# A change to a kernel

A Trainium2 kernel in Tile for eight cores. Each change is traced through the code before it is run; then its result is given, and at the end why.

## The reference

~~~python
import jax, jax.numpy as jnp
from jax import lax
import numpy as np
D_MODEL = 1024
BATCH = 1
SEQ = 512
DEPTH = 2
N_META = 16
BLOCK_Q = 128
N_HEADS_SB = 8
N_HEADS_FOX = 8
HEAD_DIM = D_MODEL // (N_HEADS_SB + N_HEADS_FOX)
D_SB = N_HEADS_SB * HEAD_DIM
D_FOX = N_HEADS_FOX * HEAD_DIM
D_IN_ATTN = 3 * D_SB + 3 * D_FOX + N_HEADS_FOX
D_FF = 2816
POOL_WINDOWS = (2, 4, 8, 16)
N_POOL_GROUPS = len(POOL_WINDOWS)
POOL_GROUP = D_MODEL // N_POOL_GROUPS
RMS_EPS = 1e-6
N_EVEN = (DEPTH + 1) // 2
N_ODD = DEPTH // 2
kernel_name = "hybrid_stickbreak_fox_pool_macaron"
def rms_norm(x, g):
    xf = x.astype(jnp.float32)
    y = xf * lax.rsqrt(jnp.mean(xf * xf, axis=-1, keepdims=True) + RMS_EPS)
    return (y * g.astype(jnp.float32)).astype(x.dtype)
def swiglu(h, w_in, w_out):
    u = h @ w_in
    gate, up = u[..., :D_FF], u[..., D_FF:]
    return (jax.nn.silu(gate) * up) @ w_out
def attn_mixer(h, w_in, b_f, w_out):
    B, L, _ = h.shape
    proj = h @ w_in
    offs = np.cumsum([0, D_SB, D_SB, D_SB, D_FOX, D_FOX, D_FOX])
    def heads(i, n):
        t = proj[..., offs[i]:offs[i + 1]]
        return t.reshape(B, L, n, HEAD_DIM).transpose(0, 2, 1, 3)
    qa, ka, va = heads(0, N_HEADS_SB), heads(1, N_HEADS_SB), heads(2, N_HEADS_SB)
    qb, kb, vb = heads(3, N_HEADS_FOX), heads(4, N_HEADS_FOX), heads(5, N_HEADS_FOX)
    f_logit = proj[..., offs[6]:]
    log_f = jax.nn.log_sigmoid(f_logit.astype(jnp.float32) + b_f.astype(jnp.float32))
    c = jnp.cumsum(log_f, axis=1).transpose(0, 2, 1)
    scale = HEAD_DIM ** -0.5
    starts = [0] + list(range(N_META, L, BLOCK_Q))
    ends = starts[1:] + [L]
    out_sb, out_fox = [], []
    for q0, q1 in zip(starts, ends):
        tpos = jnp.arange(q0, q1)[:, None]
        spos = jnp.arange(q1)[None, :]
        strict = spos < tpos
        causal = spos <= tpos
        z = jnp.einsum('bhqd,bhkd->bhqk', qa[:, :, q0:q1], ka[:, :, :q1]).astype(jnp.float32) * scale
        log_not = jnp.where(strict, jax.nn.log_sigmoid(-z), 0.0)
        rest = lax.cumsum(log_not, axis=3, reverse=True) - log_not
        a_w = jnp.where(strict, jnp.exp(jax.nn.log_sigmoid(z) + rest), 0.0)
        out_sb.append(jnp.einsum('bhqk,bhkd->bhqd', a_w.astype(va.dtype), va[:, :, :q1]))
        s = jnp.einsum('bhqd,bhkd->bhqk', qb[:, :, q0:q1], kb[:, :, :q1]).astype(jnp.float32) * scale
        s = s + c[:, :, q0:q1, None] - c[:, :, None, :q1]
        p = jax.nn.softmax(jnp.where(causal, s, -jnp.inf), axis=-1)
        out_fox.append(jnp.einsum('bhqk,bhkd->bhqd', p.astype(vb.dtype), vb[:, :, :q1]))
    o_sb = jnp.concatenate(out_sb, axis=2).transpose(0, 2, 1, 3).reshape(B, L, D_SB)
    o_fox = jnp.concatenate(out_fox, axis=2).transpose(0, 2, 1, 3).reshape(B, L, D_FOX)
    return jnp.concatenate([o_sb, o_fox], axis=-1) @ w_out
def pool_mixer(h, w_pool, scale):
    B, L, _ = h.shape
    hf = h.astype(jnp.float32).reshape(B, L, N_POOL_GROUPS, POOL_GROUP)
    cs0 = jnp.concatenate([jnp.zeros((B, 1, N_POOL_GROUPS, POOL_GROUP), jnp.float32),
                           jnp.cumsum(hf, axis=1)], axis=1)
    t = jnp.arange(L)
    pooled = []
    for g, w in enumerate(POOL_WINDOWS):
        cg = cs0[:, :, g]
        upper = cg[:, 1:]
        lower = jnp.concatenate([jnp.zeros((B, w - 1, POOL_GROUP), jnp.float32),
                                 cg[:, :L - w + 1]], axis=1)
        cnt = jnp.minimum(t + 1, w).astype(jnp.float32)[None, :, None]
        pooled.append((upper - lower) / cnt - hf[:, :, g])
    p = jnp.stack(pooled, axis=2).astype(h.dtype)
    y = jnp.einsum('blgc,gcd->blgd', p, w_pool).reshape(B, L, D_MODEL)
    return y * scale
def setup_float32(seed: int = 0) -> dict:
    key = jax.random.key(0)
    ks = jax.random.split(key, 20)
    f32 = jnp.float32
    nrm = lambda k, shp, s: jax.random.normal(k, shp, f32) * s
    return {
        "x": nrm(ks[0], (BATCH, SEQ, D_MODEL), 1.0),
        "meta_tokens": nrm(ks[1], (N_META, D_MODEL), 1.0),
        "g_ffn1": 1.0 + nrm(ks[2], (DEPTH, D_MODEL), 0.02),
        "w_ffn1_in": nrm(ks[3], (DEPTH, D_MODEL, 2 * D_FF), D_MODEL ** -0.5),
        "w_ffn1_out": nrm(ks[4], (DEPTH, D_FF, D_MODEL), D_FF ** -0.5),
        "g_mix": 1.0 + nrm(ks[5], (DEPTH, D_MODEL), 0.02),
        "g_ffn2": 1.0 + nrm(ks[6], (DEPTH, D_MODEL), 0.02),
        "w_ffn2_in": nrm(ks[7], (DEPTH, D_MODEL, 2 * D_FF), D_MODEL ** -0.5),
        "w_ffn2_out": nrm(ks[8], (DEPTH, D_FF, D_MODEL), D_FF ** -0.5),
        "w_attn_in": nrm(ks[9], (N_EVEN, D_MODEL, D_IN_ATTN), D_MODEL ** -0.5),
        "b_forget": 2.0 + nrm(ks[10], (N_EVEN, N_HEADS_FOX), 0.1),
        "w_attn_out": nrm(ks[11], (N_EVEN, D_SB + D_FOX, D_MODEL), (D_SB + D_FOX) ** -0.5),
        "w_pool": nrm(ks[12], (N_ODD, N_POOL_GROUPS, POOL_GROUP, POOL_GROUP), POOL_GROUP ** -0.5),
        "pool_scale": 1.0 + nrm(ks[13], (N_ODD, D_MODEL), 0.02),
        "g_final": 1.0 + nrm(ks[14], (D_MODEL,), 0.02),
    }
def reference_float32(x, meta_tokens, g_ffn1, w_ffn1_in, w_ffn1_out, g_mix, g_ffn2,
              w_ffn2_in, w_ffn2_out, w_attn_in, b_forget, w_attn_out,
              w_pool, pool_scale, g_final):
    B = x.shape[0]
    meta = jnp.broadcast_to(meta_tokens[None].astype(x.dtype), (B, N_META, D_MODEL))
    h = jnp.concatenate([meta, x], axis=1)
    for layer in range(DEPTH):
        h = h + 0.5 * swiglu(rms_norm(h, g_ffn1[layer]), w_ffn1_in[layer], w_ffn1_out[layer])
        u = rms_norm(h, g_mix[layer])
        i = layer // 2
        if layer % 2 == 0:
            h = h + attn_mixer(u, w_attn_in[i], b_forget[i], w_attn_out[i])
        else:
            h = h + pool_mixer(u, w_pool[i], pool_scale[i])
        h = h + 0.5 * swiglu(rms_norm(h, g_ffn2[layer]), w_ffn2_in[layer], w_ffn2_out[layer])
    return rms_norm(h, g_final)[:, N_META:]
_drawn_inputs = setup_float32
def setup_float32(seed=0):
    import zlib
    import numpy as np
    out = dict(_drawn_inputs(seed))
    spreads = {}
    factors = {'g_ffn1': 4.646,
     'g_mix': 3.177,
     'g_ffn2': 5.957,
     'b_forget': 49.592,
     'pool_scale': 18.685,
     'g_final': 8.22}
    for name, (base, spread) in spreads.items():
        noise = np.random.default_rng([zlib.crc32(name.encode()), seed]).standard_normal(out[name].shape)
        drawn = base * np.exp(spread * noise) if base else spread * noise
        out[name] = __import__('jax').numpy.asarray(drawn.astype(out[name].dtype))
    for name, factor in factors.items():
        out[name] = (out[name] * factor).astype(out[name].dtype)
    return out
def setup_inputs():
    return {k: jnp.asarray(v).astype(jnp.bfloat16) for k, v in setup_float32(0).items()}
def reference(**inputs):
    out = reference_float32(**{k: v.astype(jnp.float32) for k, v in inputs.items()})
    return jax.tree.map(lambda v: v.astype(jnp.bfloat16), out)
~~~

## The kernel

This version passes the check below. Parts that the changes do not touch are left out, as marked.

~~~python
from concourse import mybir
import concourse.bass as bass
G8 = [list(range(8))]
ACT = mybir.ActivationFunctionType
ALU = mybir.AluOpType
AX = mybir.AxisListType
BF = mybir.dt.bfloat16
F32 = mybir.dt.float32
TH = 264
OWN = 33
HALO = 15
EXT = OWN + HALO
# ... lines 13 to 18 stand in the diff
        "w_ffn1_out": (None, c8, None),
        "w_ffn2_out": (None, c8, None),
    }
class K:
    def __init__(self, tc, ins, outs):
        self.tc, self.nc, self.ins, self.out = tc, tc.nc, ins, outs[0]
        self.alt = 0
    def pt(self, shape, dt, name, tag=None):
        if tag is None:
            return self.ph.tile(shape, dt, name=name)
        return self.ph.tile(shape, dt, name=name, tag=tag, bufs=2)
    def phase(self, name):
        return self.tc.tile_pool(name=name, bufs=1, reuse_waits="tile")
# ... lines 32 to 37 stand in the diff
        pool = self.psx if aux else self.psm
        return pool.tile([128, n], dt, name=name, tag="x" if aux else "m")
    def evac(self, out, in_, scale=None):
        nc = self.nc
        self.alt ^= 1
        if self.alt:
            if scale is None:
                nc.scalar.copy(out, in_)
            else:
                nc.scalar.activation(out, in_, ACT.Copy, scale=scale)
        else:
            if scale is None:
                nc.vector.tensor_copy(out, in_)
            else:
                nc.vector.tensor_scalar(out, in_, scale, None, ALU.mult)
    def consts(self):
        nc = self.nc
        self.ident = self.sb([128, 128], BF, "ident")
        self.identf = self.sb([128, 128], F32, "identf")
        self.ones = self.sb([128, 128], BF, "ones")
        self.onesf = self.sb([128, 128], F32, "onesf")
        self.mones = self.sb([128, 128], BF, "mones")
        self.mtri = self.sb([128, 128], BF, "mtri")
# ... lines 61 to 68 stand in the diff
        nc.vector.memset(zero[:], 0.0)
        nc.vector.memset(self.ones[:], 1.0)
        nc.vector.memset(self.mones[:], -1.0)
        def sel(out, in_, fill, mult, step, op, base=0):
            g.affine_select(out[:], in_[:], [[step, 128]], op, fill, base=base, channel_multiplier=mult)
        sel(self.ident, zero, 1.0, 1, -1, ALU.not_equal)
        sel(self.identf, zero, 1.0, 1, -1, ALU.not_equal)
        sel(self.mtri, self.mones, 0.0, 1, -1, ALU.is_ge)
        sel(self.trif, self.onesf, 0.0, -1, 1, ALU.is_ge)
        sel(self.nm_sb, zero, NEG, -1, 1, ALU.is_gt)
# ... lines 79 to 186 stand in the diff
        nc = self.nc
        n = min(128, FF - 128 * m)
        s = self.sb([128, TH], BF, f"s{key}{m}", tag="sil")
        if tanh:
            t = self.sb([128, TH], F32, f"t{key}{m}", tag="tnh")
            nc.scalar.activation(t[0:n], gp[0:n, 0:TH], ACT.Tanh, scale=0.5)
            nc.vector.scalar_tensor_tensor(s[0:n], t[0:n], 1.0, gp[0:n, 0:TH], ALU.add, ALU.mult)
# ... lines 194 to 266 stand in the diff
            (recv,) = cc.sems
# ... lines 268 to 302 stand in the diff
    def qkv(self, h, hn):
        nc, wa = self.nc, self.wa
        out = []
        for k in range(2):
            p = self.ps(f"qk{h}{k}")
            for c in range(8):
                nc.tensor.matmul(p[:, 0:TH], wa[:, c, 128 * k:128 * k + 128], hn[:, :, c, :], start=c == 0, stop=c == 7)
            t = self.pt([128, TH], BF, f"qkT{h}{k}")
            self.evac(t[:], p[:, 0:TH], 0.125 if k == 0 else None)
            out.append(t)
        hc = self.pt([128, 8, TH], BF, f"hc{h}")
        for lo, eng in ((0, nc.vector), (5, nc.gpsimd)):
            hi = 5 if lo == 0 else 8
            eng.tensor_copy(hc[:, lo:hi, :].rearrange("p c (r j) -> p c r j", j=OWN), hn[:, :, lo:hi, :].rearrange("p r c j -> p c r j"))
        v = self.pt([128, 3, 128], BF, f"v{h}")
        fl = self.pt([128, 3], F32, f"fl{h}")
        nc.vector.memset(fl[:], 0.0)
        for i, (a, b) in enumerate(CH):
# ... lines 321 to 357 left out
    def attn(self, hq, hn):
# ... lines 359 to 373 left out
        for hk, i, s0, n in chunks:
            p, t0, W = zmm("z", hk, i, s0, n, True)
            sp = self.pt([128, TH], BF, f"sp{hq}{hk}{i}")
# ... lines 377 to 413 left out
        def fox2(i):
            _, t0, n, mx, pr = fx[i]
# ... lines 416 to 452 left out
        o = self.ps(f"ofx{hq}", aux=True)
        ch = [(hk, i, (b - a) * OWN, a * OWN if hk == hq else 0) for hk in range(hq + 1) for i, (a, b) in enumerate(CH)]
        for x, (hk, i, n, t0) in enumerate(ch):
            nc.tensor.matmul(o[64:128, t0:TH], self.v[hk][0:n, i, 64:128], pT[0:n, 3 * hk + i, t0:TH], start=x == 0, stop=x == nch - 1, skip_group_check=True)
        nc.vector.tensor_copy(self.oT[hq][64:128], o[64:128, 0:TH])
    def o_exchange(self, h):
        nc = self.nc
        ob = self.sb([128, 8, OWN], BF, f"ob{h}")
        with self.tc.collective(replica_groups=G8, shared_outs=[ob[:]], sems=1) as cc:
            (recv,) = cc.sems
            inc = cc.remote_dma_broadcast_einops(ob[:], self.oT[h][:].rearrange("p (s j) -> p s j", j=OWN), remote_sem=recv, rearrange="R p S f -> S p R f")
            cc.wait_inc(recv, inc, acquire=[ob[:]])
        self.ob[h] = ob
    def oproj(self, h):
        nc = self.nc
        ob = self.ob[h]
        p = self.ps(f"op{h}")
        for f in range(8):
# ... lines 471 to 491 stand in the diff
            w = float(2 << g)
            for k in range(2):
                nc.vector.tensor_scalar(self.rc[0][:, 2 * g + k, :], t1[:], w, None, ALU.min)
            nc.vector.memset(self.rc[1][:, 2 * g:2 * g + 2, :], 1.0 / w)
# ... lines 496 to 526 stand in the diff
        s16 = self.pt([128, 2, EXT], F32, f"s16{h}", tag="s16")
        def add(o, i, sh):
            lo = 2 * sh - 1
            nc.vector.tensor_tensor(o[:, :, lo:EXT], i[:, :, lo:EXT], i[:, :, lo - sh:EXT - sh], ALU.add)
        add(s2, u[:], 1)
        add(s4, s2[:, 2:8], 2)
        add(s8, s4[:, 2:6], 4)
        add(s16, s8[:, 2:4], 8)
        pm = self.pt([128, 8, OWN], F32, f"pm{h}", tag="pm")
        for g, s in enumerate((s2, s4, s8, s16)):
            nc.vector.tensor_tensor(pm[:, 2 * g:2 * g + 2], s[:, 0:2, HALO:EXT], self.rc[h][:, 2 * g:2 * g + 2], ALU.mult)
        pb = self.pt([128, 8, OWN], BF, f"pb{h}", tag="pb")
        nc.vector.tensor_tensor(pb[:], pm[:], u[:, :, HALO:EXT], ALU.subtract)
        p = self.ps(f"py{h}")
        for c in range(8):
            g, mo = c // 2, c % 2
            for k in range(2):
                nc.tensor.matmul(p[:, OWN * c:OWN * c + OWN], self.wp[:, g, k, 128 * mo:128 * mo + 128], pb[:, 2 * g + k, :], start=k == 0, stop=k == 1)
# ... lines 545 to 554 stand in the diff
        ft = self.sb([OWN, 1024], BF, f"ft{h}")
        self.evac(ft[:], p[0:OWN, :])
        e = self.pt([OWN, 8, 1024], BF, f"fe{h}")
        with self.tc.collective(replica_groups=G8, shared_outs=[e[:]], sems=1) as cc:
            (recv,) = cc.sems
            inc = cc.remote_dma_broadcast_einops(e[:], ft[:], remote_sem=recv, repeat="R p f -> S p R f")
            cc.wait_inc(recv, inc, acquire=[e[:]])
        o = self.out[0]
        if h == 0:
            nc.sync.dma_start(out=o[0:17], in_=e[16:33, 0, :])
            nc.sync.dma_start(out=o[17:248].rearrange("(r j) d -> j r d", j=OWN), in_=e[:, 1:8, :])
# ... lines 566 to 588 stand in the diff
        hn = self.hn[h]
        return lambda c: hn[:, :, c, :]
    def run(self):
        nc, tc = self.nc, self.tc
        E = mybir.EngineType
# ... lines 594 to 677 stand in the diff
~~~

## The check

Each version is built for the chip and then run in the instruction-level simulator with its race detector on. The run must end, and the outputs must be finite and agree with the reference within bounds. A version can fail by a data race, a semaphore race, a deadlock, NaN or inf, wrong values, a read of memory that it has not written, or a refusal by the build. The simulator fills memory that was never written with NaN and refuses most reads of bytes that still belong to an earlier tile. Tile gives a tile its slot at its first write; tiles of one tag take their slots in the order in which the code first writes them, while other ready work may be reordered; a deadlock over slots is found when the kernel is built.

## Change 1, to the kernel above

~~~diff
--- before.py
+++ after.py
@@ -13,6 +13,8 @@
 FF = 352
 CH = [(0, 3), (3, 6), (6, 8)]
 NEG = -1.0e30
+EPS_HI = 134 / 2.0 ** 27
+EPS_LO = 1.0e-6 - EPS_HI
 def input_shard_spec():
     c8 = ("core_a", "core_b", "hbm")
     return {
@@ -32,6 +34,8 @@
     def sb(self, shape, dt, name, tag=None, bufs=None):
         if tag is None:
             return self.one.tile(shape, dt, name=name)
+        if shape[-1] in (EXT, 8 * HALO, TH + HALO):
+            return self.ph.tile(shape, dt, name=name, tag=tag, bufs=2)
         return self.rot.tile(shape, dt, name=name, tag=tag)
     def ps(self, name, dt=F32, aux=False):
         n = 512 if dt == F32 else 1024
@@ -61,8 +65,11 @@
         self.trif = self.sb([128, 128], F32, "trif")
         self.nm_sb = self.sb([128, 128], BF, "nm_sb")
         self.nm_fx = self.sb([128, 128], BF, "nm_fx")
-        self.mhalf = self.sb([128, EXT], F32, "mhalf")
-        nc.vector.memset(self.mhalf[:], -0.5)
+        self.oinv = self.sb([128, 128], BF, "oinv")
+        nc.vector.memset(self.oinv[:], 1.0 / 1024.0)
+        self.eps = self.sb([1, 2, EXT], BF, "eps")
+        nc.vector.memset(self.eps[:, 0, :], EPS_HI)
+        nc.vector.memset(self.eps[:, 1, :], EPS_LO)
         zero = self.sb([128, 128], F32, "zero")
         g = nc.gpsimd
         nc.vector.memset(self.onesf[:], 1.0)
@@ -79,108 +86,99 @@
         sel(self.nm_fx, zero, NEG, 1, -1, ALU.is_ge)
     def load_vectors(self):
         nc, ins = self.nc, self.ins
-        vt = self.sb([64, 128], BF, "vt")
-        vecs = [ins["g_ffn1"][0], ins["g_ffn1"][1], ins["g_mix"][0], ins["g_mix"][1],
-                ins["g_ffn2"][0], ins["g_ffn2"][1], ins["pool_scale"][0], ins["g_final"]]
-        names = ["f10", "f11", "m0", "m1", "f20", "f21", "ps", "fin"]
-        for i, v in enumerate(vecs):
-            eng = nc.gpsimd if i % 2 else nc.scalar
-            eng.dma_start(out=vt[8 * i:8 * i + 8, :], in_=v.rearrange("(c p) -> c p", p=128))
+        self.vt = vt = self.sb([64, 128], BF, "vt")
+        self.vnames = ["f10", "f11", "m0", "m1", "f20", "f21", "ps", "fin"]
+        for i, n in enumerate(("g_ffn1", "g_mix", "g_ffn2")):
+            nc.scalar.dma_start(out=vt[16 * i:16 * i + 16, :], in_=ins[n].rearrange("l (c p) -> (l c) p", p=128))
+        nc.scalar.dma_start(out=vt[48:56, :], in_=ins["pool_scale"][0].rearrange("(c p) -> c p", p=128))
+        nc.scalar.dma_start(out=vt[56:64, :], in_=ins["g_final"].rearrange("(c p) -> c p", p=128))
+    def vectors(self):
+        nc = self.nc
         pv = self.ps("pv", BF, aux=True)
-        nc.tensor.transpose(pv[:, 0:64], vt[:], self.ident[0:64, 0:64])
+        nc.tensor.transpose(pv[:, 0:64], self.vt[:], self.ident[0:64, 0:64])
         gv = self.sb([128, 64], F32, "gv")
         nc.vector.tensor_copy(gv[:], pv[:, 0:64])
-        self.g = {n: gv[:, 8 * i:8 * i + 8] for i, n in enumerate(names)}
-    def win_load(self, name, layer, tag, split=1):
-        nc = self.nc
-        w = self.wp2.tile([128, 8, 704], BF, name=tag, tag="wi")
-        src = self.ins[name][layer].rearrange("(c p) f -> p c f", p=128)
+        self.g = {n: gv[:, 8 * i:8 * i + 8] for i, n in enumerate(self.vnames)}
+    def win_load(self, name, layer, tag, split=8):
+        nc = self.nc
+        w = self.wp3.tile([128, 8, 704], BF, name=tag, tag="wi")
+        src = self.ins[name][layer].rearrange("(c p) (t f) -> p c t f", p=128, t=2)
         step = 8 // split
-        for s in range(split):
-            cs = slice(s * step, s * step + step)
-            nc.sync.dma_start(out=w[:, cs, 0:FF], in_=src[:, cs, bass.ds(self.pid * FF, FF)])
-            nc.sync.dma_start(out=w[:, cs, FF:704], in_=src[:, cs, bass.ds(self.pid * FF + 2816, FF)])
-        return w
+        out = []
+        def piece(c):
+            def go():
+                nc.sync.dma_start(out=w[:, c, :].rearrange("p (t f) -> p t f", t=2), in_=src[:, c, :, bass.ds(self.pid * FF, FF)])
+            return w[0:1, c, 0:1], go
+        return w, [piece(c) for c in range(8)]
     def wout_load(self, name, layer, tag):
         nc = self.nc
-        w = self.wp2.tile([128, 3, 1024], BF, name=tag, tag="wo")
+        w = self.wp3.tile([128, 3, 1024], BF, name=tag, tag="wo")
         src = self.ins[name][layer]
-        nc.sync.dma_start(out=w[:, 0:2, :], in_=src[0:256].rearrange("(c p) f -> p c f", p=128))
-        nc.sync.dma_start(out=w[0:96, 2, :], in_=src[256:352])
-        return w
+        def piece(m):
+            n = min(128, FF - 128 * m)
+            def go():
+                nc.sync.dma_start(out=w[0:n, m, :], in_=src[128 * m:128 * m + n])
+            return w[0:1, m, 0:1], go
+        return w, [piece(m) for m in range(3)]
+    def pump(self, n=1):
+        for _ in range(n):
+            if self.loads:
+                touch, go = self.loads.pop(0)
+                self.nc.vector.memset(touch, 0.0)
+                go()
     def start(self):
         nc, ins = self.nc, self.ins
         x, meta = ins["x"][0], ins["meta_tokens"]
-        self.xt = [self.pt([88, 1024], BF, f"xt{i}") for i in range(6)]
-        nc.sync.dma_start(out=self.xt[0][0:16, :], in_=meta[:, :])
-        nc.sync.dma_start(out=self.xt[0][16:88, :], in_=x[0:72])
-        for i in range(1, 3):
-            nc.sync.dma_start(out=self.xt[i][:], in_=x[88 * i - 16:88 * i + 72])
-    def start2(self):
-        nc, ins = self.nc, self.ins
-        x, meta = ins["x"][0], ins["meta_tokens"]
-        for i in range(3, 6):
-            nc.sync.dma_start(out=self.xt[i][:], in_=x[88 * i - 16:88 * i + 72])
-        hcat = self.dram.tile([TH, 1024], BF, name="hcat")
-        nc.gpsimd.dma_start(out=hcat[0:16], in_=meta[:, :])
-        nc.gpsimd.dma_start(out=hcat[16:TH], in_=x[0:248])
-        self.ow = [self.pt([OWN, 1024], BF, f"ow{h}") for h in range(2)]
-        nc.sync.dma_start(out=self.ow[1][:], in_=x[bass.ds(self.pid * OWN + 248, OWN)])
-        nc.sync.dma_start(out=self.ow[0][:], in_=hcat[bass.ds(self.pid * OWN, OWN)])
-    def first_norm(self, h):
-        nc = self.nc
-        hn = self.pt([128, 8, TH], BF, f"hn0_{h}")
-        xn = []
-        for i in range(3):
-            t = self.xt[3 * h + i]
-            junk = self.pt([88, 1024], BF, f"junk{i % 2}")
-            ss = self.pt([88, 1], F32, f"ss{h}{i}")
-            if i % 2 == 0:
-                nc.scalar.activation(junk[:], t[:], ACT.Square, accum_out=ss[:])
-            else:
-                nc.vector.scalar_tensor_tensor(junk[:], t[:], 1.0, t[:], ALU.mult, ALU.mult, accum_out=ss[:])
-            rs = self.pt([88, 1], F32, f"rs{h}{i}")
-            self.rstd_pow(rs[:], ss[:])
-            n = self.pt([88, 1024], BF, f"xn{h}{i}")
-            nc.vector.tensor_scalar(n[:], t[:], rs[:], None, ALU.mult)
-            xn.append(n)
-        self.hn0[h] = hn
+        self.own = [self.sb([49, 1024], BF, "ownA"), self.sb([OWN, 1024], BF, "ownB")]
+        e = self.own[0]
+        nc.scalar.dma_start(out=e[0:16], in_=meta[:, :])
+        nc.sync.dma_start(out=e[16:32], in_=x[bass.ds(((self.pid + 7) & 7) * OWN + 17, 16)])
+        nc.sync.dma_start(out=e[32:49], in_=x[bass.ds(self.pid * OWN, 17)])
+        nc.sync.dma_start(out=self.own[1][:], in_=x[bass.ds(self.pid * OWN + 248, OWN)])
+    def selector(self):
+        nc = self.nc
+        si = self.sb([49, OWN], mybir.dt.int32, "si")
+        nc.gpsimd.iota(si[:], [[-1, OWN]], base=0, channel_multiplier=1)
+        sf = self.sb([49, OWN], F32, "sf")
+        nc.vector.tensor_copy(sf[:], si[:])
+        pi = self.sb([128, 8], mybir.dt.int32, "pi")
+        nc.gpsimd.iota(pi[:], [[1, 8]], base=0, channel_multiplier=0)
+        pq = self.sb([128, 8], F32, "pq")
+        nc.vector.tensor_copy(pq[:], pi[:])
+        self.pf = self.sb([128, 1], F32, "pf")
+        nc.vector.tensor_copy(self.pf[:], pq[:, bass.ds(self.pidv, 1)])
+        off = self.sb([128, 1], F32, "off")
+        m = self.sb([128, 1], F32, "first")
+        nc.vector.tensor_scalar(m[:], self.pf[:], 1.0, -1.0, ALU.min, ALU.add)
+        dl = self.sb([64, 1], F32, "dl")
+        nc.vector.memset(dl[:], 0.0)
+        nc.vector.memset(dl[0:32], 1016.0)
+        nc.vector.memset(dl[0:16], 16.0)
+        nc.vector.tensor_scalar(off[0:49], dl[0:49], m[0:49], 16.0, ALU.mult, ALU.add)
+        self.sel = self.sb([49, OWN], BF, "sel")
+        nc.vector.tensor_scalar(self.sel[:], sf[:], off[0:49], None, ALU.is_equal)
+    def own_res(self, h):
+        nc = self.nc
+        r = self.sb([128, 8, EXT], F32, f"hres{h}")
+        p = self.ps(f"owp{h}", aux=True)
         for c in range(8):
-            p = self.ps(f"xtp{h}{c}", BF, aux=True)
-            for i in range(3):
-                nc.tensor.transpose(p[:, 88 * i:88 * i + 88], xn[i][:, 128 * c:128 * c + 128], self.ident[0:88, 0:88])
-            if c % 2:
-                nc.scalar.activation(hn[:, c, :], p[:, 0:TH], ACT.Copy, scale=self.g["f10"][:, c:c + 1])
-            else:
-                nc.vector.tensor_scalar(hn[:, c, :], p[:, 0:TH], self.g["f10"][:, c:c + 1], None, ALU.mult)
-    def own_res(self):
-        nc = self.nc
-        self.h = []
-        for h in range(2):
-            r = self.sb([128, 8, EXT], F32, f"hres{h}")
-            p = self.ps(f"owp{h}", BF, aux=True)
-            for c in range(8):
-                o = 34 * c
-                nc.tensor.transpose(p[:, o:o + OWN], self.ow[h][:, 128 * c:128 * c + 128], self.ident[0:OWN, 0:OWN])
-            nc.vector.tensor_copy(r[:, :, HALO:EXT], p[:, 0:272].rearrange("p (c j) -> p c j", j=34)[:, :, 0:OWN])
-            self.h.append(r)
-    def rstd_pow(self, out, in_):
-        nc = self.nc
-        nc.vector.tensor_scalar(out, in_, 1.0 / 1024.0, 1e-6, ALU.mult, ALU.add)
-        nc.gpsimd.tensor_tensor(out, out, self.mhalf[0:out.shape[0], 0:out.shape[1]], ALU.pow)
-    def rstd(self, key, n, in_):
+            s = self.sel[:] if h == 0 else self.ident[0:OWN, 0:OWN]
+            nc.tensor.matmul(p[:, OWN * c:OWN * c + OWN], self.own[h][:, 128 * c:128 * c + 128], s, start=True, stop=True)
+        nc.vector.tensor_copy(r[:, :, HALO:EXT], p[:, 0:TH].rearrange("p (c j) -> p c j", j=OWN))
+        self.h.append(r)
+    def warm(self, n):
+        p = self.ps("warm")
+        for _ in range(n):
+            self.nc.tensor.matmul(p[:, 0:512], self.ones[:], self.wz[:], start=True, stop=True)
+    def rstd(self, key, n, v):
         nc = self.nc
         I32 = mybir.dt.int32
-        v = self.sb([128, n], F32, f"rv{key}", tag=f"rv{n}")
-        i = self.sb([128, n], I32, f"ri{key}", tag=f"ri{n}")
         y = self.sb([128, n], F32, f"ry{key}", tag=f"ry{n}")
         t = self.sb([128, n], F32, f"rt{key}", tag=f"rt{n}")
-        nc.vector.tensor_scalar(v[:], in_, 1.0 / 1024.0, 1e-6, ALU.mult, ALU.add)
-        nc.vector.tensor_scalar(i[:], v[:].bitcast(I32), 1, None, ALU.logical_shift_right)
-        nc.vector.tensor_scalar(y[:].bitcast(I32), i[:], -1.0, float(0x5F3759DF), ALU.mult, ALU.add)
+        nc.vector.tensor_scalar(y[:].bitcast(I32), v.bitcast(I32), -0.5, float(0x5F3759DF), ALU.mult, ALU.add)
         for _ in range(2):
             nc.vector.scalar_tensor_tensor(t[:], y[:], -0.5, y[:], ALU.mult, ALU.mult)
-            nc.vector.tensor_tensor(t[:], t[:], v[:], ALU.mult)
+            nc.vector.tensor_tensor(t[:], t[:], v, ALU.mult)
             nc.vector.scalar_tensor_tensor(y[:], t[:], 1.5, y[:], ALU.add, ALU.mult)
         return y
     def glu(self, key, act, m, gp, up, tanh):
@@ -194,73 +192,79 @@
         else:
             nc.scalar.activation(s[0:n], gp[0:n, 0:TH], ACT.Silu)
         nc.vector.tensor_tensor(act[0:n, m, :], s[0:n], up[0:n, 0:TH], ALU.mult)
-    def ffn_first(self, key, hn, w, act):
-        nc = self.nc
-        ps = [(self.ps(f"g{key}{m}"), self.ps(f"u{key}{m}")) for m in range(3)]
-        for c in range(8):
-            for m in range(3):
-                n = min(128, FF - 128 * m)
-                for dst, off in zip(ps[m], (0, FF)):
+    def ffn(self, key, rhs, w, wo, ext=None, tanh=False):
+        nc = self.nc
+        lo = 0 if ext is None else HALO
+        act = self.sb([128, 3, TH + lo], BF, f"act{key}", tag=f"act{lo}")
+        if ext == 0:
+            nc.gpsimd.memset(act[:, :, 0:HALO], 0.0)
+        elif ext == 1:
+            nc.gpsimd.tensor_copy(act[0:96, :, 0:HALO], self.act0[0:96, :, TH:TH + HALO])
+            nc.gpsimd.tensor_copy(act[96:128, 0:2, 0:HALO], self.act0[96:128, 0:2, TH:TH + HALO])
+        self.act0 = act
+        for m in range(3):
+            n = min(128, FF - 128 * m)
+            gp, up = self.ps(f"g{key}{m}"), self.ps(f"u{key}{m}")
+            for dst, off in ((gp, 0), (up, FF)):
+                for c in range(8):
                     o = off + 128 * m
-                    nc.tensor.matmul(dst[0:n, 0:TH], w[:, c, o:o + n], hn[:, c, :], start=c == 0, stop=c == 7)
-        for m in range(3):
-            self.glu(key, act, m, ps[m][0], ps[m][1], False)
-    def ffn(self, key, rhs, w, wo, ext=None, tanh=False, first=None):
-        nc = self.nc
-        act = self.sb([128, 3, TH], BF, f"act{key}", tag="act")
-        if first is not None:
-            self.ffn_first(key, first, w, act)
+                    nc.tensor.matmul(dst[0:n, 0:TH], w[:, c, o:o + n], rhs(c), start=c == 0, stop=c == 7)
+                if off == 0:
+                    yield
+            self.glu(key, act[:, :, lo:TH + lo], m, gp, up, tanh)
             yield
-        else:
-            for m in range(3):
-                n = min(128, FF - 128 * m)
-                gp, up = self.ps(f"g{key}{m}"), self.ps(f"u{key}{m}")
-                for dst, off in ((gp, 0), (up, FF)):
-                    for c in range(8):
-                        o = off + 128 * m
-                        nc.tensor.matmul(dst[0:n, 0:TH], w[:, c, o:o + n], rhs(c), start=c == 0, stop=c == 7)
-                    if off == 0:
-                        yield
-                self.glu(key, act, m, gp, up, tanh)
-                yield
-        if ext is None:
-            P = self.sb([128, 8, 8, OWN], BF, f"P{key}", tag="P")
-            off = 0
-        else:
-            P = ext
-            off = HALO
-        self.P[key] = P
+        w_ = OWN + lo
+        self.P[key] = P = [self.sb([128, 8, 4, w_], BF, f"P{key}{k}", tag=f"P{k}{w_}") for k in range(2)]
         for f in range(8):
             op = self.ps(f"o{key}{f}")
             for m in range(3):
                 n = min(128, FF - 128 * m)
-                nc.tensor.matmul(op[:, 0:TH], wo[0:n, m, 128 * f:128 * f + 128], act[0:n, m, :], start=m == 0, stop=m == 2)
-            self.evac(P[:, :, f, off:off + OWN], op[:, 0:TH].rearrange("p (r j) -> p r j", j=OWN), 0.25 if tanh else 0.5)
+                nc.tensor.matmul(op[:, 0:TH + lo], wo[0:n, m, 128 * f:128 * f + 128], act[0:n, m, :], start=m == 0, stop=m == 2)
+            a = op[:, 0:TH + lo]
+            src = bass.AP(a.tensor, a.offset, [a.ap[0], [OWN, 8], [1, w_]])
+            self.evac(P[f // 4][:, :, f % 4, :], src, 0.25 if tanh else 0.5)
+            if f == 3:
+                self.Q[key] = [self.reduce(key + "0", P[0], w_)]
+            if f == 7:
+                self.Q[key].append(self.reduce(key + "1", P[1], w_))
             yield
     def reduce(self, key, P, n):
-        q = self.sb([128, 8 * n], BF, f"q{key}", tag=f"q{n}")
+        q = self.sb([128, 4 * n], BF, f"q{key}", tag=f"q{key[-1]}{n}")
         src = P[:].rearrange("p s c j -> p s (c j)")
         with self.tc.collective(replica_groups=G8, shared_outs=[q[:]], shared_ins=[P[:]], sems=1) as cc:
             (recv,) = cc.sems
             inc = cc.remote_dma_broadcast_einops(q[:], src, remote_sem=recv, reduce="R p S f -> S p f", op=ALU.add)
             cc.wait_inc(recv, inc, acquire=[q[:]], acquire_for_writing=[P[:]])
         return q[:].rearrange("p (c j) -> p c j", j=n)
-    def norm_rstd(self, key, h, lo):
+    def mean_start(self, key, n):
+        nc = self.nc
+        sp = self.ps(f"ssp{key}", aux=True)
+        for e in range(2):
+            nc.tensor.matmul(sp[:, 0:n], self.ones[0:1, :], self.eps[0:1, e, 0:n], start=e == 0, stop=False, skip_group_check=True)
+        return sp
+    def absorb(self, key, h, Q, g, lo):
         nc = self.nc
         n = EXT - lo
         sq = self.sb([128, 8, n], BF, f"sq{key}", tag=f"sq{n}")
-        nc.scalar.activation(sq[:], h[:, :, lo:EXT], ACT.Square)
-        sp = self.ps(f"ssp{key}", aux=True)
+        hg = self.sb([128, 8, n], F32, f"hg{key}", tag=f"hg{n}")
+        for k in range(2):
+            c = slice(4 * k, 4 * k + 4)
+            if Q is not None:
+                nc.vector.tensor_tensor(h[:, c, lo:EXT], h[:, c, lo:EXT], Q[k], ALU.add)
+            nc.scalar.activation(sq[:, c], h[:, c, lo:EXT], ACT.Square)
+        nc.vector.tensor_tensor(hg[:], h[:, :, lo:EXT], g.unsqueeze(2).to_broadcast([128, 8, n]), ALU.mult)
+        return sq, hg
+    def normed(self, key, sq, hg, out):
+        nc = self.nc
+        n = sq.shape[2]
+        sp = self.mean_start(key, n)
         for c in range(8):
-            nc.tensor.matmul(sp[:, 0:n], self.ones[:], sq[:, c, :], start=c == 0, stop=c == 7)
-        return self.rstd(key, n, sp[:, 0:n])
+            nc.tensor.matmul(sp[:, 0:n], self.oinv[:], sq[:, c, :], start=False, stop=c == 7, skip_group_check=True)
+        rs = self.rstd(key, n, sp[:, 0:n])
+        nc.vector.tensor_tensor(out, hg[:], rs[:].unsqueeze(1).to_broadcast([128, 8, n]), ALU.mult)
     def norm(self, key, h, g, lo, out):
-        nc = self.nc
-        n = EXT - lo
-        hg = self.sb([128, 8, n], F32, f"hg{key}", tag=f"hg{n}")
-        nc.vector.tensor_tensor(hg[:], h[:, :, lo:EXT], g.unsqueeze(2).to_broadcast([128, 8, n]), ALU.mult)
-        rs = self.norm_rstd(key, h, lo)
-        nc.vector.tensor_tensor(out, hg[:], rs[:].unsqueeze(1).to_broadcast([128, 8, n]), ALU.mult)
+        sq, hg = self.absorb(key, h, None, g, lo)
+        self.normed(key, sq, hg, out)
     def gather(self, key, mine, n, tag="hn"):
         e = self.sb([128, 8, n], BF, f"e{key}", tag=f"{tag}{n}")
         with self.tc.collective(replica_groups=G8, shared_outs=[e[:]], sems=1) as cc:
@@ -268,35 +272,49 @@
             inc = cc.remote_dma_broadcast_einops(e[:], mine, remote_sem=recv, repeat="R p f -> S p R f")
             cc.wait_inc(recv, inc, acquire=[e[:]])
         return e
-    def norm_gather(self, key, h, g, halo=False):
-        nc = self.nc
-        n = 8 * OWN + (8 * HALO if halo else 0)
-        mine = self.sb([128, n], BF, f"mine{key}", tag=f"mine{n}")
-        self.norm(key, h, g, HALO, mine[:, 0:8 * OWN].rearrange("p (c j) -> p c j", j=OWN))
+    def norm_gather(self, key, h, g, pre=None, halo=False):
+        nc = self.nc
+        n = 8 * OWN
+        sq, hg = pre or self.absorb(key, h, None, g, HALO)
+        mine = self.sb([128, n], BF, f"mine{key}", tag="mine")
+        self.normed(key, sq, hg, mine[:].rearrange("p (c j) -> p c j", j=OWN))
+        e = self.gather(key, mine[:], n)
         if halo:
-            nc.gpsimd.tensor_copy(mine[:, 8 * OWN:n].rearrange("p (c j) -> p c j", j=HALO), h[:, :, EXT - HALO:EXT])
-        e = self.gather(key, mine[:], n)
-        v = e[:, :, 0:8 * OWN].rearrange("p r (c j) -> p r c j", j=OWN)
-        return e, v
+            hm = self.sb([128, 8 * HALO], BF, f"hm{key}", tag="hm")
+            nc.vector.tensor_copy(hm[:].rearrange("p (c j) -> p c j", j=HALO), h[:, :, EXT - HALO:EXT])
+            self.es[key[-1]] = self.gather("h" + key, hm[:], 8 * HALO, tag="eh")
+        return e[:].rearrange("p r (c j) -> p r c j", j=OWN)
     def upd(self, h, q, lo):
         self.nc.vector.tensor_tensor(h[:, :, lo:EXT], h[:, :, lo:EXT], q, ALU.add)
     def attn_weights(self):
         nc = self.nc
         src = self.ins["w_attn_in"][0].rearrange("(c p) f -> p c f", p=128)
-        wa = self.sb([128, 8, 385], BF, "wa")
-        for k, b in enumerate((0, 1536, 512, 2048, 1024, 2560)):
-            nc.sync.dma_start(out=wa[:, :, 64 * k:64 * k + 64], in_=src[:, :, bass.ds(self.pid * 64 + b, 64)])
-        nc.sync.dma_start(out=wa[:, :, 384:385], in_=src[:, :, bass.ds(self.pid + 3072, 1)])
-        self.wa = wa
-        wo = self.sb([128, 8, 1024], BF, "wo")
+        self.wa = wa = self.sb([128, 8, 385], BF, "wa")
+        def piece(k, b, n, m):
+            def go():
+                nc.sync.dma_start(out=wa[:, :, k:k + n], in_=src[:, :, bass.ds(self.pid * m + b, n)])
+            return wa[0:1, 0, k:k + 1], go
+        out = [piece(64 * k, b, 64, 64) for k, b in enumerate((0, 1536, 512, 2048, 1024, 2560))]
+        out.append(piece(384, 3072, 1, 1))
+        return out
+    def attn_wo(self):
+        nc = self.nc
+        self.wo = wo = self.sb([128, 8, 1024], BF, "wo")
         so = self.ins["w_attn_out"][0]
-        nc.sync.dma_start(out=wo[0:64], in_=so[0:512].rearrange("(r p) f -> p r f", p=64))
-        nc.sync.dma_start(out=wo[64:128], in_=so[512:1024].rearrange("(r p) f -> p r f", p=64))
-        self.wo = wo
-        bfb = self.sb([128, 1], BF, "bfb")
-        nc.sync.dma_start(out=bfb[:], in_=self.ins["b_forget"][0:1, bass.ds(self.pid, 1)].to_broadcast([128, 1]))
+        def piece(k, r):
+            def go():
+                a = 512 * k + 64 * r
+                nc.sync.dma_start(out=wo[64 * k:64 * k + 64, r:r + 2], in_=so[a:a + 128].rearrange("(r p) f -> p r f", p=64))
+            return wo[64 * k:64 * k + 1, r, 0:1], go
+        return [piece(k, r) for k in range(2) for r in range(0, 8, 2)]
+    def attn_bias(self):
+        nc = self.nc
+        self.bfb = self.sb([128, 1], BF, "bfb")
+        nc.sync.dma_start(out=self.bfb[:], in_=self.ins["b_forget"][0:1, bass.ds(self.pid, 1)].to_broadcast([128, 1]))
+    def attn_setup(self):
+        nc = self.nc
         self.bf = self.sb([128, 1], F32, "bf")
-        nc.vector.tensor_copy(self.bf[:], bfb[:])
+        nc.vector.tensor_copy(self.bf[:], self.bfb[:])
         self.valid = self.sb([128, 3], F32, "valid")
         nc.vector.memset(self.valid[:], 1.0)
         nc.gpsimd.affine_select(self.valid[:, 2:3], self.valid[:, 2:3], [[0, 1]], ALU.is_gt, 0.0, base=66, channel_multiplier=-1)
@@ -471,21 +489,20 @@
             for r in range(8):
                 nc.tensor.matmul(p[:, OWN * f:OWN * f + OWN], self.wo[:, r, 128 * f:128 * f + 128], ob[:, r, :], start=r == 0, stop=r == 7)
         self.upd(self.h[h], p[:, 0:TH].rearrange("p (c j) -> p c j", j=OWN), HALO)
+    def pool_w(self):
+        nc = self.nc
+        self.wp = wp = self.sb([128, 4, 2, 256], BF, "wp")
+        def go():
+            nc.sync.dma_start(out=wp[:], in_=self.ins["w_pool"][0].rearrange("g (k p) d -> p g k d", p=128))
+        return [(wp[0:1, 0, 0, 0:1], go)]
     def pool_setup(self):
         nc = self.nc
-        wp = self.sb([128, 4, 2, 256], BF, "wp")
-        nc.sync.dma_start(out=wp[:], in_=self.ins["w_pool"][0].rearrange("g (k p) d -> p g k d", p=128))
-        self.wp = wp
         t1 = self.sb([128, OWN], F32, "t1")
         ti = self.sb([128, OWN], mybir.dt.int32, "ti")
         nc.gpsimd.iota(ti[:], [[1, OWN]], base=1, channel_multiplier=0)
         nc.vector.tensor_copy(t1[:], ti[:])
-        pf = self.sb([128, 1], F32, "pf")
-        pi = self.sb([128, 8], mybir.dt.int32, "pi")
-        nc.gpsimd.iota(pi[:], [[1, 8]], base=0, channel_multiplier=0)
-        pq = self.sb([128, 8], F32, "pq")
-        nc.vector.tensor_copy(pq[:], pi[:])
-        nc.vector.tensor_scalar(pf[:], pq[:, bass.ds(self.pidv, 1)], float(OWN), None, ALU.mult)
+        pf = self.sb([128, 1], F32, "pf33")
+        nc.vector.tensor_scalar(pf[:], self.pf[:], float(OWN), None, ALU.mult)
         nc.vector.tensor_scalar(t1[:], t1[:], pf[:], None, ALU.add)
         self.rc = [self.sb([128, 8, OWN], F32, f"rc{h}") for h in range(2)]
         for g in range(4):
@@ -496,31 +513,20 @@
         nc.vector.reciprocal(self.rc[0][:], self.rc[0][:])
     def pool_bufs(self):
         nc = self.nc
-        self.P2 = [self.pt([128, 8, 8, EXT], BF, f"P2_{h}") for h in range(2)]
         self.hz = self.pt([128, 2, 9, 8 * HALO], BF, "hz")
-        nc.vector.memset(self.P2[0][:, 0, :, 0:HALO], 0.0)
         nc.vector.memset(self.h[0][:, :, 0:HALO], 0.0)
+        nc.gpsimd.memset(self.hz[:, 0, 0, :], 0.0)
     def halo_res(self, h, e):
         nc = self.nc
-        n = 8 * OWN
         z = self.hz
-        if h == 0:
-            nc.gpsimd.memset(z[:, 0, 0, :], 0.0)
-        nc.gpsimd.tensor_copy(z[:, h, 1:9, :], e[:, :, n:n + 8 * HALO])
+        nc.gpsimd.tensor_copy(z[:, h, 1:9, :], e[:])
         if h == 0:
             nc.gpsimd.tensor_copy(z[:, 1, 0, :], z[:, 0, 8, :])
         nc.vector.tensor_copy(self.h[h][:, :, 0:HALO], z[:, h, bass.ds(self.pidv, 1), :].rearrange("p o (c j) -> p (o c) j", j=HALO))
-    def halo_part(self, h):
-        nc = self.nc
-        P = self.P2[h]
-        nc.gpsimd.tensor_copy(P[:, 1:8, 0:4, 0:HALO], P[:, 0:7, 0:4, OWN:EXT])
-        nc.vector.tensor_copy(P[:, 1:8, 4:8, 0:HALO], P[:, 0:7, 4:8, OWN:EXT])
-        if h == 0:
-            nc.gpsimd.tensor_copy(self.P2[1][:, 0, :, 0:HALO], P[:, 7, :, OWN:EXT])
-    def pool(self, h):
+    def pool(self, h, pre):
         nc = self.nc
         u = self.pt([128, 8, EXT], F32, f"u{h}", tag="u")
-        self.norm(f"pl{h}", self.h[h], self.g["m1"], 0, u[:])
+        self.normed(f"pl{h}", pre[0], pre[1], u[:])
         s2 = self.pt([128, 8, EXT], F32, f"s2{h}", tag="s2")
         s4 = self.pt([128, 6, EXT], F32, f"s4{h}", tag="s4")
         s8 = self.pt([128, 4, EXT], F32, f"s8{h}", tag="s8")
@@ -545,10 +551,10 @@
         y = self.pt([128, 8, OWN], F32, f"y{h}", tag="y")
         nc.vector.tensor_tensor(y[:], p[:, 0:TH].rearrange("p (c j) -> p c j", j=OWN), self.g["ps"].unsqueeze(2).to_broadcast([128, 8, OWN]), ALU.mult)
         self.upd(self.h[h], y[:], HALO)
-    def final(self, h):
+    def final(self, h, pre):
         nc = self.nc
         fo = self.sb([128, 8, OWN], BF, f"fo{h}")
-        self.norm(f"fin{h}", self.h[h], self.g["fin"], HALO, fo[:])
+        self.normed(f"fin{h}", pre[0], pre[1], fo[:])
         p = self.ps(f"fp{h}", BF, aux=True)
         for c in range(8):
             nc.tensor.transpose(p[0:OWN, 128 * c:128 * c + 128], fo[:, c, :], self.ident[:])
@@ -566,23 +572,22 @@
         else:
             nc.sync.dma_start(out=o[248:512].rearrange("(r j) d -> j r d", j=OWN), in_=e[:])
     def post(self, key, h, g, halo=False, ext=False):
+        lo = 0 if ext else HALO
+        pre = self.absorb(key, self.h[h], self.Q[key], self.g["m1" if ext else g], lo)
+        yield
         if ext:
-            self.halo_part(h)
-            q = self.reduce(key, self.P[key], EXT)
-        else:
-            q = self.reduce(key, self.P[key], OWN)
+            self.pool(h, pre)
+            yield
+            pre = None
+        self.hn[h] = self.norm_gather(g + key, self.h[h], self.g[g], pre=pre, halo=halo)
         yield
-        self.upd(self.h[h], q, 0 if ext else HALO)
-        if ext:
-            self.pool(h)
-        self.es[h], self.hn[h] = self.norm_gather(key, self.h[h], self.g[g], halo=halo)
-        yield
-    def weave(self, main, side, plan):
+    def weave(self, main, side, plan, pump={}):
         step = 0
         for _ in main:
             step += 1
             for _ in range(plan.get(step, 0)):
                 next(side, None)
+            self.pump(pump.get(step, 0))
         for _ in side:
             pass
     def rhs(self, h):
@@ -594,84 +599,83 @@
         self.pid = nc.sync.partition_id()
         self.pidv = nc.vector.partition_id()
         self.qT, self.kT, self.v, self.fl, self.nl, self.cb = {}, {}, {}, {}, {}, {}
-        self.hn0, self.hn, self.es, self.P, self.ob = {}, {}, {}, {}, {}
+        self.hn0, self.hn, self.es, self.P, self.Q, self.ob = {}, {}, {}, {}, {}, {}
         with tc.manual_schedule(engines={E.PE, E.SP, E.Activation, E.DVE, E.Pool}):
             self.body()
     def body(self):
         nc, tc = self.nc, self.tc
-        with self.phase("ph0") as self.ph:
-            self.start()
-            self.consts()
-            self.load_vectors()
-            w1i = self.win_load("w_ffn1_in", 0, "w1i", split=4)
-            self.start2()
-            w1o = self.wout_load("w_ffn1_out", 0, "w1o")
-            self.attn_weights()
-            w2i = self.win_load("w_ffn2_in", 0, "w2i")
-            w2o = self.wout_load("w_ffn2_out", 0, "w2o")
-            self.oT = [self.sb([128, TH], BF, f"oT{h}") for h in range(2)]
-            self.first_norm(0)
-            fa = self.ffn("a0", None, w1i, w1o, first=self.hn0[0])
-            next(fa)
-            self.first_norm(1)
-            for _ in fa:
-                pass
-            xa = self.post("a0", 0, "m0")
-            next(xa)
-            self.own_res()
-            self.pool_setup()
-            self.weave(self.ffn("a1", lambda c: self.hn0[1][:, c, :], w1i, w1o), xa, {5: 1})
-        w3i = self.win_load("w_ffn1_in", 1, "w3i")
-        w3o = self.wout_load("w_ffn1_out", 1, "w3o")
+        NP = {8: 1, 9: 1, 10: 1, 11: 1, 12: 1, 13: 1}
+        self.h = []
+        self.start()
+        w1i, p1i = self.win_load("w_ffn1_in", 0, "w1i")
+        for _, go in p1i:
+            go()
+        self.load_vectors()
+        self.consts()
+        self.selector()
+        self.attn_bias()
+        self.vectors()
+        w1o, p1o = self.wout_load("w_ffn1_out", 0, "w1o")
+        w2i, p2i = self.win_load("w_ffn2_in", 0, "w2i")
+        w2o, p2o = self.wout_load("w_ffn2_out", 0, "w2o")
+        w3i, p3i = self.win_load("w_ffn1_in", 1, "w3i")
+        w3o, p3o = self.wout_load("w_ffn1_out", 1, "w3o")
+        self.loads = p1o + self.attn_weights() + p2i + p2o + self.attn_wo() + p3i + p3o + self.pool_w()
+        self.oT = [self.sb([128, TH], BF, f"oT{h}") for h in range(2)]
+        self.own_res(0)
+        self.hn[0] = self.norm_gather("fa", self.h[0], self.g["f10"])
+        self.pump(3)
+        self.own_res(1)
+        self.hn[1] = self.norm_gather("fb", self.h[1], self.g["f10"])
+        self.weave(self.ffn("a0", self.rhs(0), w1i, w1o), iter(()), {}, {2: 2, 3: 1, 4: 1, 5: 1, 6: 1, 7: 1, 8: 1, 9: 1, 10: 1, 11: 1, 12: 1, 13: 1})
+        self.attn_setup()
+        xa = self.post("a0", 0, "m0")
+        self.weave(self.ffn("a1", self.rhs(1), w1i, w1o), xa, {4: 1, 5: 1}, NP)
+        w4i, p4i = self.win_load("w_ffn2_in", 1, "w4i")
+        w4o, p4o = self.wout_load("w_ffn2_out", 1, "w4o")
+        self.loads += p4i + p4o
         with self.phase("ph1") as self.ph:
             xb = self.post("a1", 1, "m0")
-            next(xb)
-            self.weave(self.attn(0, self.hn[0]), xb, {3: 1})
+            self.weave(self.attn(0, self.hn[0]), xb, {2: 1, 3: 1}, {3: 2, 4: 2, 5: 2})
             self.o_exchange(0)
+            self.pool_setup()
             at = self.attn(1, self.hn[1])
             next(at)
             next(at)
+            self.pump(4)
             self.oproj(0)
-            _, self.hn[0] = self.norm_gather("b0", self.h[0], self.g["f20"])
+            self.hn[0] = self.norm_gather("b0", self.h[0], self.g["f20"])
             next(at)
             next(at)
-            self.weave(self.ffn("c0", self.rhs(0), w2i, w2o, tanh=True), at, {1: 1, 2: 1, 3: 1, 4: 1, 5: 1, 6: 2})
+            self.weave(self.ffn("c0", self.rhs(0), w2i, w2o, tanh=True), at, {1: 1, 2: 1, 3: 1, 4: 1, 5: 1, 6: 2}, NP)
             self.o_exchange(1)
         with self.phase("ph2") as self.ph:
             self.pool_bufs()
             xa = self.post("c0", 0, "f11", halo=True)
-            next(xa)
             self.oproj(1)
-            _, self.hn[1] = self.norm_gather("b1", self.h[1], self.g["f20"])
-            self.weave(self.ffn("c1", self.rhs(1), w2i, w2o), xa, {1: 1})
-            self.halo_res(0, self.es[0])
-            w4i = self.win_load("w_ffn2_in", 1, "w4i")
-            w4o = self.wout_load("w_ffn2_out", 1, "w4o")
+            self.hn[1] = self.norm_gather("b1", self.h[1], self.g["f20"])
+            self.weave(self.ffn("c1", self.rhs(1), w2i, w2o), xa, {1: 1, 2: 1}, NP)
+            self.halo_res(0, self.es["0"])
             xb = self.post("c1", 1, "f11", halo=True)
-            next(xb)
-            self.weave(self.ffn("d0", self.rhs(0), w3i, w3o, ext=self.P2[0]), xb, {5: 1})
-            self.halo_res(1, self.es[1])
+            self.weave(self.ffn("d0", self.rhs(0), w3i, w3o, ext=0), xb, {4: 1, 5: 1}, NP)
+            self.halo_res(1, self.es["1"])
             xa = self.post("d0", 0, "f21", ext=True)
-            next(xa)
-            self.weave(self.ffn("d1", self.rhs(1), w3i, w3o, ext=self.P2[1]), xa, {5: 1})
+            self.weave(self.ffn("d1", self.rhs(1), w3i, w3o, ext=1), xa, {4: 1, 5: 1, 9: 1}, NP)
             xb = self.post("d1", 1, "f21", ext=True)
-            next(xb)
-            self.weave(self.ffn("e0", self.rhs(0), w4i, w4o), xb, {5: 1})
+            self.weave(self.ffn("e0", self.rhs(0), w4i, w4o), xb, {4: 1, 5: 1, 9: 1}, NP)
         with self.phase("ph3") as self.ph:
-            q = self.reduce("e0", self.P["e0"], OWN)
             step = 0
             for _ in self.ffn("e1", self.rhs(1), w4i, w4o):
                 step += 1
+                if step == 4:
+                    pre = self.absorb("e0", self.h[0], self.Q["e0"], self.g["fin"], HALO)
                 if step == 5:
-                    self.upd(self.h[0], q, HALO)
-                    self.final(0)
-            q = self.reduce("e1", self.P["e1"], OWN)
-            self.upd(self.h[1], q, HALO)
-            self.final(1)
+                    self.final(0, pre)
+            pre = self.absorb("e1", self.h[1], self.Q["e1"], self.g["fin"], HALO)
+            self.final(1, pre)
 def kernel(tc, ins, outs):
     k = K(tc, ins, outs)
     with tc.sbuf_pool(name="one", bufs=1) as k.one, tc.sbuf_pool(name="rot", bufs=2) as k.rot, \
-            tc.sbuf_pool(name="wp2", bufs=2) as k.wp2, \
-            tc.tile_pool(name="dram", bufs=1, space=bass.MemoryType.DRAM) as k.dram, \
+            tc.sbuf_pool(name="wp3", bufs=3) as k.wp3, \
             tc.psum_pool(name="psm", bufs=6) as k.psm, tc.psum_pool(name="psx", bufs=2) as k.psx:
         k.run()
~~~

### Trace

1. Hunks in order.
 - EPS_HI and EPS_LO are added.
 - `sb` sends tagged tiles whose last dimension is 48, 120 or 279 to `self.ph`.
 - `mhalf` gives way to `oinv` and `eps`.
 - `vt` is loaded by five DMAs, and the transpose moves to `vectors`.
 - Weight loads become pieces behind `pump`, in `wp3` with three slots.
 - Inputs become `own` tiles plus a selector matmul.
 - `rstd` reads PSUM directly.
 - `ffn` widens `act` by 15 columns and splits P in two halves with two reduces.
 - `absorb`/`normed` replace `norm_rstd`, and the halo gets its own gather.
 - `wa`, `wo` and `wp` are piecewise, the pool's `pf` is reused, and `halo_part` goes.
 - `post`, `weave` and `body` get a new order.

2. Own tokens. Rows of `own[0]` are meta 0-15, previous block 16-31 and own block 32-48. For core 3, token j=0 is x index 83 = 2*33+17, row 16. Token j=16 is x index 99, row 32. Both have p-j=16, and `first` is min(3,1)-1=0, so `off`=16. For core 0 `first` is -1: rows 0-15 get 0, rows 16-31 get -1000, rows 32-48 get 16. Then j=0 picks meta row 0, j=16 picks row 32, and rows 16-31 match nothing. The wrapped read is x[248:264], in bounds and finite. All 49 rows are written by three DMAs, so zero weights multiply no NaN. The selector is right on the first, a middle and the last core.

3. `own_res` puts eight products into one bank at columns 33c, each `start=True`. Does a later start spoil an earlier product? The Trainium skill's PSUM page says `first_mm` clears bits of the bank, not data, and none of these products is added to again. The values stay. 264 columns fit in 512.

4. Mean and epsilon. `mean_start` starts with K=1, ones[0:1] by eps[0:1,e], then adds the second eps row; eight matmuls with `oinv`=1/1024 follow with `start=False`. All write the same 33 or 48 columns of one tile, whose bits the first matmul set over all 128 partitions. `eps` is 48 wide, enough for n=48, and both rows are memset. The sum is mean plus 1e-6, since 134/2^27 is exact in bf16. `warm` names a missing `wz`, but nothing calls it.

5. `rstd` now computes -0.5*int(v)+0x5F3759DF. The float rounding of that integer costs some tens of units, a relative seed change near 1e-5, removed by two Newton steps. `v` is PSUM read by VectorE with one PSUM input per instruction, which is legal. `y` and `t` are SBUF fp32 or int32.

6. Does the vector table still match its names? `l (c p) -> (l c) p` gives rows 0-15 for f10,f11, 16-31 for m0,m1, 32-47 for f20,f21, then ps and fin. It matches `vnames`. `pf` is written in `selector` before `pool_setup` multiplies it by 33.

7. Pump counts. The list is p1o 3, wa 7 (to 10), p2i 8 (18), p2o 3 (21), wo 8 (29), p3i 8 (37), p3o 3 (40), wp 1 (41), then p4i and p4o to 52. `pump(3)` gives 3, the a0 plan adds 13 (16), a1 adds 6 (22). Attention's body is left out; if attn(0) has at least four yields, steps 3 and 4 pump 4 (26), or 6 with a fifth yield. `pump(4)` gives at least 30, so `wo` is complete at 29 before `oproj(0)`. c0 brings 36, c1 42: w3 and `wp` are in before d0. d0 gives 48 and d1 54, so w4 is in before e0. c0 needs 21, which is met by 22. No matmul is traced before its load.

8. Slots of `wi` and `wo` in `wp3`. w4i is the fourth tile and takes w1i's slot; its first touch comes at c1 at the earliest, after a0 and a1 have been issued. Each piece does a VectorE memset of one element, and the DMA covers that element, so the DMA is ordered behind VectorE, which is ordered behind the old readers by the first touch. No later user holds the old weights, so no cycle appears.

9. Extended `ffn`. `act` is 279 wide. d0 zeros columns 0-14 and glu writes 15-278. d1 copies d0's columns 264-278. For m=2 only partitions 0-95 exist, and the copies are [0:96] for all m and [96:128] for m 0-1, so no unwritten bytes are read. `self.act0` is d0's tile when d1 starts, because the d0 generator has ended; its tag has two slots in ph2. The output AP steps 33, count 8, width 48: last element 231+47=278, in bounds. Block r covers tokens 33r-15 to 33r+32, the wanted halo plus own. With lo=0 it reduces to the old pattern.

10. Reduces. P[0] gets f=0..3, all evacuated before the f==3 reduce; P[1] gets f=4..7 before the second. `q` is 4*n wide, and `absorb` adds Q[k] to channels 4k..4k+3. All cores trace the same collectives in the same order. Could a rot tag of two slots be exhausted? Q c0 is read at c1 step 1, before c1 reduces; a0's Q is read at step 4 of a1. That closes.

11. `hn264` rotation: fa, fb, m0a0, m0a1, b0, b1, f11c0, f11c1, f21d0, f21d1. Each third tile follows the last traced use: m0a0 after ffn a0, b0 after attn(0), f11c0 after c0. m0a1 yields to b1 only after attn(1) has ended. No blocked first write remains.

12. Phase pool. Tiles with last dimension 48, 120 or 279 and a tag arise only in c0's and c1's halo gathers and in d0/d1, all inside ph2. Before ph1 the last dimensions are 33, 264, 132 and the like. `self.ph` is not used early.

13. Halo residual. `hm` copies the last 15 columns after absorb c0 or c1. `halo_res(0)` precedes d0's absorb and `halo_res(1)` precedes d1's. hz row 0 is memset, and for h=1 it takes row 8 of h=0. Core 0's zero halo gives v=1e-6, finite.

14. `pool` reads normed u, then updates h; `post` sets pre to None and absorbs afresh, so f21 is normed on the updated h. `final` uses pre from step 4, after e0's Q.

15. Space. `wp3` adds 17408 B. ph2 grows to about 46 KB, with some of that moved from rot, and the 384-wide gather and ph0 disappear. The estimate near 180 KB is well below 208 KB; ph1's left-out tiles prevent a full sum.

16. The forecast is a pass. The riskiest new access is the widened `act` read across the halo, closed by the split copies `[0:96]` and `[96:128, 0:2]` and by the AP ending at 278. Some doubt stays with the builder's handling of `& 7` in a register index and with reduces placed inside the ffn.

Verdict before the run: it passes the check (chance of passing: 77 in 100).

### Result

The version passed the check.

## Why change 1 passed

A near version gave wrong values:

~~~text
AssertionError: relative error 3.047726e-01 > 2e-2
assert 0.30477259109980204 < 0.02
~~~

From that version to this one:

~~~diff
--- before.py
+++ after.py
@@ -149,5 +149,11 @@
         nc.vector.tensor_copy(self.pf[:], pq[:, bass.ds(self.pidv, 1)])
         off = self.sb([128, 1], F32, "off")
-        nc.vector.tensor_scalar(off[:], self.pf[:], 1.0, 16.0, ALU.min, ALU.mult)
+        m = self.sb([128, 1], F32, "first")
+        nc.vector.tensor_scalar(m[:], self.pf[:], 1.0, -1.0, ALU.min, ALU.add)
+        dl = self.sb([64, 1], F32, "dl")
+        nc.vector.memset(dl[:], 0.0)
+        nc.vector.memset(dl[0:32], 1016.0)
+        nc.vector.memset(dl[0:16], 16.0)
+        nc.vector.tensor_scalar(off[0:49], dl[0:49], m[0:49], 16.0, ALU.mult, ALU.add)
         self.sel = self.sb([49, OWN], BF, "sel")
         nc.vector.tensor_scalar(self.sel[:], sf[:], off[0:49], None, ALU.is_equal)
~~~

The easiest place to break is the row choice on core 0. A row of `own[0]` is taken where p-j equals `off`.

On cores 1 to 7, 16 on every row is right: rows 16-31 hold the previous block, and rows 0-15 then match nothing. Core 0 needs three values: meta rows 0-15 need p-j=0, rows 16-31 hold the wrapped `x[248:264]` and must match nothing, and rows 32-48 need 16.

The line that keeps this right is `nc.vector.tensor_scalar(off[0:49], dl[0:49], m[0:49], 16.0, ALU.mult, ALU.add)`. On core 0 `m` is -1, so `off` is 0, -1000 and 16. On the others `m` is 0 and `off` is 16.

The near version's `min(pf,1)*16` gives core 0 a zero on all 49 rows. Then j=16 to 31 take x[248] to x[263], and j=32 takes row 32, which is x[0] where x[16] belongs. That makes 17 wrong tokens, all finite. It fits the message `relative error 3.047726e-01 > 2e-2`, since attention likely carries them on to later tokens. The rule comes from the code: the one-hot matrix must follow the row layout on every core.

On a chip. No chip run of this version is shown, and a pass in the simulator leaves that open.

The trace in hindsight. The forecast was right. Step 2 decided it, working core 0 with all three row groups and the wrapped read. The recount gives 13 pumps in a0, 6 for each `NP` use, a load list of 52, a last index of 231+47=278, and 17408 B more in `wp3`. Step 16 ranked the widened `act` as the riskiest access, while the near run places a real fault in the selector that step 2 had closed. The pass settles step 16's doubts about `& 7` in a register index and about the reduces inside `ffn`. Step 7 rested on the left-out attention body for its yields, and the space figures in step 15 were estimates.

To carry over. When per-core loads with a wrapped index are joined by a one-hot selector matmul, work out the selector for core 0 separately over every row group, including the rows that must match nothing.
